# A change to a kernel

A Trainium2 kernel in raw Bass for eight cores. Each change is traced through the code before it is run; then its result is given, and at the end why.

## The inputs

From the reference program:

~~~python
D_MODEL = 1024
BATCH = 1
SEQ = 1024
DEPTH = 1
N_META = 16
D_RNN = 1280
LRU_BLOCKS = 10
LRU_BLOCK = D_RNN // LRU_BLOCKS
CONV_WIDTH = 4
LRU_C = 8.0
N_HEADS = 8
HEAD_DIM = 128
KV_RANK = 256
IDX_HEADS = 8
IDX_DIM = 64
TOPK_MAX = 256
Q_BLOCK = 128
D_FF = 4 * D_MODEL
DEEPNORM_ALPHA = (2.0 * DEPTH) ** 0.25
DEEPNORM_BETA = (8.0 * DEPTH) ** -0.25
LN_EPS = 1e-5
NEG_INF = -1e30
IN_SPLITS = (D_RNN, D_RNN, N_HEADS * HEAD_DIM, KV_RANK, IDX_HEADS * IDX_DIM, IDX_DIM, IDX_HEADS, D_MODEL, D_MODEL)
D_IN = sum(IN_SPLITS)
kernel_name = "hybrid_rglru_dsa_gated_deepnorm"
_drawn_inputs = setup_inputs
def setup_inputs(seed: int = 0) -> dict:
    key = jax.random.key(seed)
    ks = jax.random.split(key, 32)
    f32 = jnp.float32
    def nrm(k, shape, scale):
        return jax.random.normal(k, shape, f32) * scale
    u = jax.random.uniform(ks[10], (DEPTH, D_RNN), f32, 0.9, 0.999)
    a0 = u ** (1.0 / LRU_C)
    lam = jnp.log(a0) - jnp.log1p(-a0)
    return {
        "x": nrm(ks[0], (BATCH, SEQ, D_MODEL), 1.0),
        "meta_tokens": nrm(ks[1], (N_META, D_MODEL), 1.0),
        "ln_in_g": 1.0 + nrm(ks[2], (D_MODEL,), 0.02),
        "ln_in_b": nrm(ks[3], (D_MODEL,), 0.02),
        "w_in": nrm(ks[4], (DEPTH, D_MODEL, D_IN), D_MODEL ** -0.5),
        "conv_w": nrm(ks[5], (DEPTH, CONV_WIDTH, D_RNN), CONV_WIDTH ** -0.5),
        "conv_b": nrm(ks[6], (DEPTH, D_RNN), 0.02),
        "w_rg_a": nrm(ks[7], (DEPTH, LRU_BLOCKS, LRU_BLOCK, LRU_BLOCK), LRU_BLOCK ** -0.5),
        "b_rg_a": nrm(ks[8], (DEPTH, D_RNN), 0.02),
        "w_rg_x": nrm(ks[9], (DEPTH, LRU_BLOCKS, LRU_BLOCK, LRU_BLOCK), LRU_BLOCK ** -0.5),
        "b_rg_x": nrm(ks[11], (DEPTH, D_RNN), 0.02),
        "lru_lambda": lam,
        "kv_norm_g": 1.0 + nrm(ks[12], (DEPTH, KV_RANK), 0.02),
        "w_uk": nrm(ks[13], (DEPTH, N_HEADS, KV_RANK, HEAD_DIM), KV_RANK ** -0.5),
        "w_uv": nrm(ks[14], (DEPTH, N_HEADS, KV_RANK, HEAD_DIM), KV_RANK ** -0.5),
        "w_branch_a": nrm(ks[15], (DEPTH, D_RNN, D_MODEL), D_RNN ** -0.5),
        "w_branch_b": nrm(ks[16], (DEPTH, N_HEADS * HEAD_DIM, D_MODEL), (N_HEADS * HEAD_DIM) ** -0.5),
        "w_out": nrm(ks[17], (DEPTH, D_MODEL, D_MODEL), D_MODEL ** -0.5 * DEEPNORM_BETA),
        "ln1_g": 1.0 + nrm(ks[18], (DEPTH, D_MODEL), 0.02),
        "ln1_b": nrm(ks[19], (DEPTH, D_MODEL), 0.02),
        "w_up": nrm(ks[20], (DEPTH, D_MODEL, D_FF), D_MODEL ** -0.5),
        "b_up": nrm(ks[21], (DEPTH, D_FF), 0.02),
        "w_down": nrm(ks[22], (DEPTH, D_FF, D_MODEL), D_FF ** -0.5 * DEEPNORM_BETA),
        "b_down": nrm(ks[23], (DEPTH, D_MODEL), 0.02),
        "ln2_g": 1.0 + nrm(ks[24], (DEPTH, D_MODEL), 0.02),
        "ln2_b": nrm(ks[25], (DEPTH, D_MODEL), 0.02),
    }
def setup_inputs(seed=0):
    import zlib
    import numpy as np
    out = dict(_drawn_inputs(seed))
    spreads = {}
    factors = {'meta_tokens': 3.285,
     'conv_b': 2.818,
     'b_rg_a': 200.0,
     'b_rg_x': 64.0,
     'kv_norm_g': 8.0,
     'ln1_g': 2.785,
     'ln1_b': 2.688,
     'b_up': 4.592,
     'b_down': 19.037,
     'ln2_g': 23.186,
     'ln2_b': 22.849,
     'w_rg_a': 3.266}
    for name, (base, spread) in spreads.items():
        noise = np.random.default_rng([zlib.crc32(name.encode()), seed]).standard_normal(out[name].shape)
        drawn = base * np.exp(spread * noise) if base else spread * noise
        out[name] = __import__('jax').numpy.asarray(drawn.astype(out[name].dtype))
    for name, factor in factors.items():
        out[name] = (out[name] * factor).astype(out[name].dtype)
    return out
~~~

## The kernel

This version passes the check below. Parts that the changes do not touch are left out, as marked.

~~~python
from contextlib import ExitStack
import concourse.bass as bass
from concourse import mybir
F32 = mybir.dt.float32
F32R = mybir.dt.float32r
I32 = mybir.dt.int32
BF16 = mybir.dt.bfloat16
ALU = mybir.AluOpType
ACT = mybir.ActivationFunctionType
CORES = 8
P = 128
D = 1024
KC = D // P
S = 1024
META = 16
T = S + META
# ... lines 17 to 19 left out
NB = D_RNN // P
# ... lines 21 to 25 left out
N_KV = RANK + IDX_DIM + IDX_HEADS
TOPK = 256
D_FF = 4096
HALF = 512
# ... lines 30 to 34 left out
SCALE = float(P) ** -0.5
# ... lines 36 to 40 left out
N_IN = NT + 2
# ... lines 42 to 48 left out
GATE_AT = KC * P
UNITS = [("qidx", i, UNIT) for i in range(2)] + [("kv", i, KC // 2 * N_KV) for i in range(2)]
UNITS += [("q", i, UNIT) for i in range(4)] + [("g", i, UNIT) for i in range(5)]
FIRST_LRU = len(UNITS)
UNITS += [("lru", b, (KC * P if b < NB else 0) + (2 * P if b >= 2 else 0)) for b in range(NB + 2)]
# ... lines 54 to 58 left out
UNIT_OF = {(name, i): u for u, (name, i, _) in enumerate(UNITS)}
# ... lines 60 to 65 left out
EARLY_UNITS = [u for u, (name, _, _) in enumerate(UNITS) if name in ("qidx", "q", "g")]
TAIL_SLOTS = [0, 1] + [H_FIRST + s for s in range(H_SLOTS)]
TAIL_CYCLE = TAIL_SLOTS[:4] + [E_SLOTS - 1] + TAIL_SLOTS[4:]
def slot_of(u):
    name, i, _ = UNITS[u]
# ... lines 71 to 79 left out
LRU_SPLIT = KC * P
HIGH_ROWS = 3
IS_SPLIT = [name == "kv" or (name == "lru" and i < NB) for name, i, _ in UNITS[:FIRST_TAIL]]
POOL_LOW = [(name, i) in (("kv", 0), ("lru", 0)) for name, i, _ in UNITS[:FIRST_TAIL]]
ACC_UNITS = {"q0": ("q", 0, 2), "q1": ("q", 2, 2), "g0": ("g", 0, 2), "g1": ("g", 2, 2), "g2": ("g", 4, 1),
# ... lines 85 to 92 left out
def tail_jobs():
# ... lines 94 to 98 left out
    jobs += [fill.pop(0), ("late", "drive", NB - 2)]
    for s in range(NT + 3):
        jobs += [("score", s, 0)] if s < NT else []
        jobs += [("late", "state", NB - 2)] if s == 0 else []
        jobs += [fill.pop(0)] if fill else []
# ... lines 104 to 118 left out
JOBS = tail_jobs()
TAIL_SPLIT = [UNIT_OF[n, i] for n, i, _ in UNITS[FIRST_TAIL:] if n in ("ba", "bb", "wo", "up", "dn")]
ACC_JOBS = [n for n, j in enumerate(JOBS) if j[0] == "acc"]
# ... lines 122 to 128 left out
ROUND_OF = [sum(j[0] == "turn" for j in JOBS[:n]) for n in range(len(JOBS))]
# ... lines 130 to 142 left out
def key_chunk(j):
    return (0, META) if j == 0 else (META + P * (j - 1), P)
def f32(ap):
    return ap.bitcast(F32)
def r32(ap):
    return ap.bitcast(F32R)
def refine_rsqrt(dve, var, sd, rs, tmp):
    dve.reciprocal(rs, sd)
    dve.drain()
    dve.scalar_tensor_tensor(out=tmp, in0=rs, scalar=rs, in1=var, op0=ALU.mult, op1=ALU.mult)
    dve.drain()
    dve.tensor_scalar(tmp, tmp, -0.5, 1.5, ALU.mult, ALU.add)
    dve.drain()
    dve.tensor_tensor(rs, rs, tmp, ALU.mult)
    dve.drain()
PARAMS = ("conv0", "conv1", "conv2", "conv3", "conv_b", "b_a", "b_x", "lam")
# ... lines 159 to 165 stand in the diff
        return es.enter_context(nc.sbuf_tensor(name, shape, dt))
    def sem(name):
        return nc.alloc_semaphore(name=name)
    ident = sb("ident", [P, P])
    unit_row = sb("unit_row", [P, NT, HEADS, OWN], BF16)
    par = sb("par", [P, len(PARAMS), NB])
    rate = sb("rate", [P, NB])
    lam_tmp = sb("lam_tmp", [P, 6, NB])
    lam_unit = sb("lam_unit", [P, NB], I32)
    core_id = sb("core_id", [1, 1], I32)
    qpos = sb("qpos", [P, 1])
    widx = sb("widx", [P, IDX_HEADS])
    w_widx = sb("w_widx", [P, KC, IDX_HEADS])
    pick = sb("pick", [P, BIAS_ROWS], F32R)
    eps = sb("eps", [P, 1])
    warm = sb("warm", [P, 1])
    zeros = sb("zeros", [P, KC, TP - T])
    stats = sb("stats", [P, N_IN, 2, 6])
    mv = sb("mv", [P, N_IN + 2, 2])
    var, sd, scale, tmp = (sb(n, [P, N_IN + 2]) for n in ("var", "sd", "scale", "tmp"))
    x_sum, x_shift, x_ssq = (sb(n, [P, N_IN]) for n in ("x_sum", "x_shift", "x_ssq"))
    k_stats = sb("k_stats", [P, 6])
    k_mv = sb("k_mv", [P, CHUNKS, 2])
    c_ms = sb("c_ms", [P, CHUNKS])
    kv_sd = sb("kv_sd", [P, CHUNKS, 2])
# ... lines 191 to 197 stand in the diff
        at = -(-nc.sbuf_base // 32) * 32
        sb(name, [P, columns])
        return at
    def at_columns(name, base, first, columns, dt=F32):
        return nc.alloc_sbuf_tensor_at(name, [P, columns], dt, offset=base + 4 * first)[:, :]
    B = PAD + TP + 1
    ht = region("ht_region", 2 * KC * TP)
    work = region("work_region", 9 * B)
    lru_at = region("lru_region", 4 * KC // 2 * N_KV + KC * P + 2 * P + KC * P)
    early_at = region("early_region", E_SLOTS * UNIT + 2 * B - UNIT)
    gate_at = region("gate_region", 2 * 2 * P)
    hTo_at = region("hTo_region", 2 * D)
    q_at = region("q_region", D + D_RNN)
    hTo_whole = at_columns("hTo_whole", hTo_at, 0, D).rearrange("p (c n) -> p c n", c=KC)
    x_junk = at_columns("x_junk", hTo_at, D, D)
    x1, res = at_columns("x1", hTo_at, 0, D), at_columns("res", hTo_at, D, D)
    select_at = region("select_region", T + T // 2)
    ctok_at = region("ctok_region", CHUNKS * RANK)
    hsel_at = region("hsel_region", NB * P)
# ... lines 217 to 222 stand in the diff
    land += [at_columns(f"land{KV_FIRST + s}", lru_at, KVW * s, KVW) for s in range(2)]
    land += [at_columns(f"land{G_FIRST + s}", gate_at, 2 * P * s, 2 * P) for s in range(2)]
    split_low_at = {X_FIRST + s: at_columns(f"x_low{s}", lru_at, x_first[s], KC * P, F32R) for s in range(X_SLOTS)}
    split_high_at = {X_FIRST + s: at_columns(f"x_high{s}", lru_at, x_first[s] + XW, KC * P, F32R) for s in range(X_SLOTS)}
    split_low_at.update({KV_FIRST + s: at_columns(f"kv_low{s}", lru_at, KVW * s, KVW, F32R) for s in range(2)})
    split_high_at.update({KV_FIRST + s: at_columns(f"kv_high{s}", lru_at, KVW * (2 + s), KVW, F32R) for s in range(2)})
    tail_high_row = [at_columns(f"tail_high{m}", lru_at, x_first[(m + 1) % X_SLOTS], UNIT, F32R) for m in range(HIGH_ROWS)]
    tail_low = {s: at_columns(f"tail_low{s}", early_at, UNIT * s, UNIT, F32R) for s in range(E_SLOTS)}
    tail_low.update({H_FIRST + s: at_columns(f"tail_low{H_FIRST + s}", ht, UNIT * s, UNIT, F32R) for s in range(H_SLOTS)})
    ctok = at_columns("ctok", ctok_at, 0, CHUNKS * RANK).rearrange("p (j r) -> p j r", j=CHUNKS)
    hsel = at_columns("hsel", hsel_at, 0, NB * P).rearrange("p (b n) -> p b n", b=NB)
    hT = [t.rearrange("p (c t) -> p c t", c=KC) for t in (
        at_columns(f"hT{p}", ht, KC * TP * p, KC * TP, F32R) for p in range(2))]
    xin = [at_columns(f"xin{n}", work, D * n, D) for n in range(X_RING)]
    shift_in = at_columns("shift_in", work, D * X_RING, D)
    kT2 = [at_columns(f"kT2_{p}", work, D * (X_RING + 1) + T * p, T, F32R) for p in range(2)]
    k_tok = at_columns("k_tok", work, D * (X_RING + 1) + 2 * T, P)
    qs = at_columns("qs", work, D * (X_RING + 1) + 2 * T + P, IDX_HEADS * P, F32R).rearrange("p (h n) -> p h n", h=IDX_HEADS)
    relu = [at_columns(f"relu{n}", work, T * n, T) for n in range(2)]
    cbias = at_columns("cbias", work, 2 * T, T)
    scores = at_columns("scores", select_at, 0, T)
    q_tok = at_columns("q_tok", select_at, 0, IDX_HEADS * P).rearrange("p (h n) -> p h n", h=IDX_HEADS)
    sq_out = at_columns("sq_out", select_at, T, RANK)
    junk = nc.alloc_sbuf_tensor_at("junk", [P, T], BF16, offset=select_at + 4 * T)[:, :]
# ... lines 247 to 250 left out
    conv_last = at_columns("conv_last", lru_at, x_first[2], TP)
# ... lines 252 to 256 left out
    at = H_SLOTS * UNIT
    lat = at_columns("lat", ht, at, UNIT).rearrange("p (r k h j) -> p r k h j", r=RC, k=NT, h=HEADS)
    x1T = [at_columns(f"x1T{p}", ht, at + D * p, D, F32R).rearrange("p (c n) -> p c n", c=KC) for p in range(2)]
# ... lines 260 to 273 left out
    at = RC * TP
    prob = [at_columns(f"prob{n}", work, at + B * n, TP) for n in range(2)]
    order = at_columns("order", lru_at, x_first[1], T)
    at += 2 * B
    pT = [at_columns(f"pT{n}", work, at + CHUNKS * P * n, CHUNKS * P).rearrange("p (j n) -> p j n", j=CHUNKS)
          for n in range(2)]
    hs = [at_columns(f"hs{p}", at, 0, NB * P, F32R).rearrange("p (b n) -> p b n", b=NB)
          for p, at in enumerate((select_at, hsel_at))]
    mixed = at_columns("mixed", work, 4 * D, D)
    ff = [at_columns(f"ff{n}", work, 8 * D + HALF * n, HALF) for n in range(2)]
    mixT = [at_columns(f"mixT{p}", work, D * p, D, F32R).rearrange("p (c n) -> p c n", c=KC) for p in range(2)]
    ffT = [at_columns(f"ffT{p}", work, D_FF * p, D_FF, F32R).rearrange("p (c n) -> p c n", c=D_FF // P) for p in range(2)]
    ln2_g = at_columns("ln2_g", ctok_at, D, D)
    ln2_b = at_columns("ln2_b", hsel_at, 0, D)
    ps = es.enter_context(nc.psum_tensor("ps", [P, 8, HALF], F32))
    def turned_input(n):
        return ps[:, 2 * (n % 2):2 * (n % 2) + 2, :].rearrange("p b (c n) -> p (b c) n", c=4)[:, :, 0:ROWS[n]]
    ps_qidx = ps[:, 6, :]
    ps_key = ps[:, 7, :]
    ps_early = ps[:, 6, :]
    def ps_kv(j):
        return ps[0:key_chunk(j)[1], 4 + j % 2, :]
    ps_x = ps[:, 0:3, 0:THIRD]
    ps_gate = ps[:, 3:6, 0:THIRD]
    def thirds(ap):
        return ap.rearrange("p (c n) -> p c n", c=3)
    def ps_turn(m):
        return ps[:, (0 if m < EARLY_ROUNDS else 3) + m % 2, :]
    def ps_score(k):
        n, w = score_pieces(k)
        return ps[:, 0:n, 0:w]
    ps_weigh = ps[:, 5, 0:RANK]
    x_loaded = [sem(f"x_loaded{n}") for n in range(N_IN)]
    par_loaded, gain_loaded, shift_loaded, kv_g_loaded, pos_loaded, core_loaded = (sem(n) for n in (
        "par_loaded", "gain_loaded", "shift_loaded", "kv_g_loaded", "pos_loaded", "core_loaded"))
    u_loaded = [sem(f"u_loaded{s}") for s in range(SLOTS)]
    u_high, u_low_dve, u_low_pool, u_used = (sem(n) for n in ("u_high", "u_low_dve", "u_low_pool", "u_used"))
    id0, id_ready, zeroed, eps_ready, rows_ready = (sem(n) for n in (
        "id0", "id_ready", "zeroed", "eps_ready", "rows_ready"))
    lam_neg, lam_exp, lam_plus, lam_log, rate_ready = (sem(n) for n in (
        "lam_neg", "lam_exp", "lam_plus", "lam_log", "rate_ready"))
    var_ready, sd_ready, h_ready, h_turned, h_high, h_low = (sem(n) for n in (
        "var_ready", "sd_ready", "h_ready", "h_turned", "h_high", "h_low"))
    qidx_high, qidx_low, k_turned, qs_ready, k_high, k_low = (sem(n) for n in (
        "qidx_high", "qidx_low", "k_turned", "qs_ready", "k_high", "k_low"))
    kv_done, kv_squared, kv_var, kv_sd_ready, k_ready, widx_done, widx_ready = (sem(n) for n in (
        "kv_done", "kv_squared", "kv_var", "kv_sd_ready", "k_ready", "widx_done", "widx_ready"))
    cbias_ready, logits, relu_ready, summed = (sem(n) for n in ("cbias_ready", "logits", "relu_ready", "summed"))
    (x_done, x_evicted, conv_done, r_done, r_ready, i_done, i_ready, x_gated, decayed,
     folded, root_ready, driven, selected) = (sem(n) for n in (
         "x_done", "x_evicted", "conv_done", "r_done", "r_ready", "i_done", "i_ready", "x_gated", "decayed", "folded", "root_ready", "driven", "selected"))
    mask_ready = sem("mask_ready")
# ... lines 326 to 331 stand in the diff
    acc_by_act, acc_by_dve, turned, t_evicted, g_folded = (sem(n) for n in (
        "acc_by_act", "acc_by_dve", "turned", "t_evicted", "g_folded"))
    scored, biased, exped, inv_ready, weighed, o_ready = (sem(n) for n in (
        "scored", "biased", "exped", "inv_ready", "weighed", "o_ready"))
    late_loaded = {n: sem(n + "_loaded") for n in ("ln1_g", "ln1_b", "mlp_bias", "ln2_g", "ln2_b")}
    mixed_ready, x1_ready, var1, sd1, stored = (sem(n) for n in (
        "mixed_ready", "x1_ready", "var1", "sd1", "stored"))
    def loads_of(u):
        return SLOT[:u + 1].count(SLOT[u])
    def uses_of(u):
        return sum(name not in ("lru", "kv") for name, _, _ in UNITS[:u + 1])
    def wait_slot(eng, u):
        before = [v for v in range(u) if SLOT[v] == SLOT[u]]
        name, i, _ = UNITS[u]
        if name == "lru" and 1 <= i < X_SLOTS:
            eng.wait_ge(kv_done, CHUNKS)
# ... lines 348 to 356 left out
    def wait_low(eng, u):
        count = sum(IS_SPLIT[v] and POOL_LOW[v] == POOL_LOW[u] for v in range(u + 1))
        eng.wait_ge(u_low_pool if POOL_LOW[u] else u_low_dve, count)
# ... lines 360 to 369 left out
    def split_high(act, u):
        wait_loaded(act, u)
        act.activation(high(u), raw(u)[:, 0:split_columns(u)], ACT.Copy).then_inc(u_high, 1)
    def split_low(eng, u):
        eng.wait_ge(u_high, sum(IS_SPLIT[:u + 1]))
# ... lines 375 to 378 left out
    def unit_ahead(n):
        p = ACC_JOBS.index(n) + AHEAD
        if AHEAD + 2 <= p < len(ACC_JOBS):
            _, name, i = JOBS[ACC_JOBS[p]]
            family, first, _ = ACC_UNITS[name]
# ... lines 384 to 386 left out
    def tail_split_high(act, u):
# ... lines 388 to 397 left out
        act.activation(tail_parts(u)[0], raw(u), ACT.Copy).then_inc(tail_high, 1)
# ... lines 399 to 404 left out
    def wait_round(eng, m):
        if ROUNDS[m][0] == "g":
            eng.wait_ge(g_folded, sum(kind == "g" for kind, _ in ROUNDS[:m + 1]))
        elif ROUNDS[m][0] in SPLIT_KINDS:
            eng.wait_ge(x_low, sum(kind in SPLIT_KINDS for kind, _ in ROUNDS[:m + 1]))
        else:
            eng.wait_ge(t_evicted, sum(kind != "g" for kind, _ in ROUNDS[:m + 1]))
# ... lines 412 to 464 left out
    def _(sp):
# ... lines 466 to 496 left out
    def _(pool):
# ... lines 498 to 515 left out
    def _(act):
        def moments(n):
            rows, c = slice(0, ROWS[n]), slice(n, n + 1)
            act.wait_ge(x_loaded[n], 16)
            act.activation(x_junk[rows, :], xin[n % X_RING][rows, :], ACT.Copy, accum_out=x_sum[rows, c])
            act.drain()
            act.activation(x_shift[rows, c], x_sum[rows, c], ACT.Copy, scale=-1.0 / D)
            act.drain()
            act.activation(x_junk[rows, :], xin[n % X_RING][rows, :], ACT.Square, bias=x_shift[rows, c],
                           accum_out=x_ssq[rows, c])
            act.drain()
            act.activation(sd[rows, c], x_ssq[rows, c], ACT.Sqrt, scale=1.0 / D, bias=eps[rows, :]).then_inc(sd_ready, 1)
        def input_high(n):
# ... lines 529 to 532 left out
            act.activation(dst, turned_input(n), ACT.Copy).then_inc(h_high, 1)
        def kv_squares(j):
# ... lines 535 to 538 left out
            act.activation(sq_out[0:n, :], ps_kv(j)[:, 0:RANK], ACT.Square, scale=RANK ** -0.5,
                           accum_out=c_ms[0:n, j:j + 1]).then_inc(kv_squared, 1)
        def kv_roots(j):
# ... lines 542 to 544 left out
            act.activation(kv_sd[0:n, j, 0:1], c_ms[0:n, j:j + 1], ACT.Sqrt, bias=eps[0:n, :])
            act.activation(kv_sd[0:n, j, 1:2], k_mv[0:n, j, 1:2], ACT.Sqrt, bias=eps[0:n, :]).then_inc(kv_sd_ready, 1)
        def key_high(j):
            at, n = key_chunk(j)
            act.wait_ge(k_turned, j + 3)
            act.activation(kT2[0][:, at:at + n], ps_key[:, 0:n], ACT.Copy).then_inc(k_high, 1)
        def query_high():
            act.wait_ge(u_used, uses_of(UNIT_OF["qidx", 1]))
            act.activation(r32(q_tok[:, :, 0:IDX_DIM]), ps_qidx.rearrange("p (h n) -> p h n", h=IDX_HEADS),
                           ACT.Copy).then_inc(qidx_high, 1)
        def query_stack(m):
            act.wait_ge(k_turned, m + 1)
            act.activation(qs[:, 4 * m:4 * m + 4, :], ps_key.rearrange("p (h n) -> p h n", n=P),
                           ACT.Copy).then_inc(qs_ready, 1)
        def early_evict(e):
# ... lines 560 to 564 left out
            act.activation(own[:, HALF * t:HALF * t + w], ps_early[:, 0:w], ACT.Copy).then_inc(early_read, 1)
# ... lines 566 to 569 left out
        for n in range(-LEAD, N_IN + 5):
# ... lines 571 to 580 left out
            if n in (1, 2):
# ... lines 582 to 584 left out
                act.activation(w_widx[:, KC // 2 * i:KC // 2 * i + KC // 2, :], raw(u).rearrange(
                    "p (c n) -> p c n", n=N_KV)[:, :, RANK + IDX_DIM:N_KV], ACT.Copy).then_inc(widx_raw, 1)
# ... lines 587 to 598 left out
        for h in range(IDX_HEADS):
# ... lines 600 to 604 left out
            act.activation(relu[h % 2][:, 0:2 * THIRD].rearrange("p (c n) -> p c n", c=2), ps[:, 3:5, 0:THIRD], ACT.Relu)
            act.activation(relu[h % 2][:, 2 * THIRD:T], ps[:, 5, 0:T - 2 * THIRD], ACT.Relu).then_inc(relu_ready, 1)
        def tail_job(n):
# ... lines 608 to 611 left out
            if kind == "acc" and i == ACC_UNITS[name][2] - 1 and name in ACC_BY_ACT:
                act.wait_ge(u_used, acc_end(name))
                t, src, by = int(name[-1]), ps[:, ACC_BANKS[name][0], :], 1.0
# ... lines 615 to 625 left out
                act.activation(dst, src, func, scale=by).then_inc(acc_by_act, 1)
            elif kind == "turn":
                if name != "g":
# ... lines 629 to 638 left out
                    for src, dst in round_parts(m):
                        last = act.activation(dst, src, ACT.Copy, scale=0.5 if name == "mixed" else 1.0)
                    last.then_inc(t_evicted, 1)
                elif i == 2:
                    act.wait_ge(g_folded, 3)
                    act.wait_ge(mask_ready, 1)
                    act.activation(hs[0], hsel, ACT.Copy).then_inc(hs_high, 1)
                if name == "mixed" and i == 1:
                    act.wait_ge(mixed_ready, 2)
                    act.wait_ge(late_loaded["mlp_bias"], 32)
                    act.activation(bias_pair[0:2 * BIAS_GAP, :], bias_raw[0:2 * BIAS_GAP, :], ACT.Copy).then_inc(bias_high, 1)
                    for const, dst in (("ln1_g", ln1_g), ("ln1_b", ln1_b)):
                        act.dma_start(dst, io[const].partition_broadcast(P)).then_inc(late_loaded[const], 16)
            elif kind == "score":
# ... lines 653 to 659 left out
                act.activation(prob[k % 2][:, 0:pieces * w].rearrange("p (c n) -> p c n", c=pieces), ps_score(k),
                               ACT.Exp, bias=att_bias[:, k:k + 1], scale=SCALE,
                               accum_out=total[:, k:k + 1]).then_inc(exped, 1)
            elif kind == "weigh":
# ... lines 664 to 668 left out
                act.activation(o_row, ps_weigh, ACT.Copy, scale=inv[:, k:k + 1]).then_inc(o_ready, 1)
# ... lines 670 to 680 left out
            return par[:, PARAMS.index(name), b:b + 1]
        def input_copy(b):
            act.wait_ge(x_done, b + 1)
            if b >= 1:
                act.wait_ge(conv_done, b)
            else:
                act.wait_ge(summed, IDX_HEADS)
                act.wait_ge(par_loaded, 16)
            act.activation(thirds(x_pad[:, PAD:PAD + TP]), ps_x, ACT.Copy).then_inc(x_evicted, 1)
            if 3 <= b < NB - 1:
                act.wait_ge(x_gated, b - 2)
            act.drain()
            act.activation(conv_of(b), x_pad[:, PAD:PAD + TP], ACT.Identity, bias=column("conv_b", b),
                           scale=column("conv3", b)).then_inc(conv_begun, 1)
        def input_gate(g):
            act.wait_ge(i_done, g + 1)
# ... lines 697 to 702 stand in the diff
        def decay(g):
            act.wait_ge(r_done, g + 1)
            if g == 0:
                act.wait_ge(rate_ready, 1)
            act.drain()
            act.activation(thirds(r_gate), ps_gate, ACT.Tanh, bias=column("b_a", g), scale=0.5).then_inc(r_ready, 1)
            act.drain()
            if g >= 2:
                act.wait_ge(selected, g - 1)
            half = rate[:, g:g + 1]
            act.activation(a_dec[g % 2], r_gate, ACT.Exp, scale=half, bias=half)
            act.activation(th[g % 2], r_gate, ACT.Tanh, scale=half, bias=half)
            act.drain()
            act.activation(r_gate, a_dec[g % 2], ACT.Square).then_inc(decayed, 1)
        for b in range(NB):
            if b >= 1:
                input_copy(b - 1)
# ... lines 720 to 729 stand in the diff
                act.wait_ge(lam_plus, 1)
                act.activation(lam_tmp[:, 3, :], lam_tmp[:, 2, :], ACT.Ln).then_inc(lam_log, 1)
        input_copy(NB - 1)
        input_gate(NB - 3)
        root(NB - 3)
        decay(NB - 2)
        input_gate(NB - 2)
        tail_job(0)
        tail_job(1)
        root(NB - 2)
        decay(NB - 1)
        for n in range(2, len(JOBS)):
            tail_job(n)
        for e in range(2):
            half = slice(HALF * e, HALF * e + HALF)
# ... lines 745 to 747 left out
    def _(dve):
# ... lines 749 to 751 left out
        for p in range(2):
            last = dve.tensor_copy(hT[p][:, :, T:TP], zeros[:, :, :])
        last.then_inc(zeroed, 1)
        dve.memset(ctok[:, 0, :], 0.0)
        dve.memset(maskb[:, T:TP], NEG)
        def normalise(n):
# ... lines 758 to 762 left out
            dve.scalar_tensor_tensor(out=xin[n % X_RING][rows, :], in0=xin[n % X_RING][rows, :], scalar=x_shift[rows, c],
                                     in1=gain[rows, :], op0=ALU.add, op1=ALU.mult)
            dve.tensor_scalar(var[rows, c], x_ssq[rows, c], 1.0 / D, EPS, ALU.mult, ALU.add)
            dve.drain()
            refine_rsqrt(dve, var[rows, c], sd[rows, c], scale[rows, c], tmp[rows, c])
            out = h_own[:, :] if n == 0 else xin[n % X_RING][rows, :]
            dve.scalar_tensor_tensor(out=out, in0=xin[n % X_RING][rows, :], scalar=scale[rows, c], in1=shift_in[rows, :],
                                     op0=ALU.mult, op1=ALU.add).then_inc(h_ready, 1)
# ... lines 771 to 785 left out
        def key_norm(j):
# ... lines 787 to 792 left out
            dve.scalar_tensor_tensor(out=ctok[0:n, j, :], in0=ps_kv(j)[:, 0:RANK], scalar=kv_rs[0:n, j, 0:1],
                                     in1=kv_g[0:n, :], op0=ALU.mult, op1=ALU.mult)
            if j >= 1:
                dve.wait_ge(k_turned, j + 2)
            for e in range(2):
                last = dve.tensor_scalar(k_tok[0:n, IDX_DIM * e:IDX_DIM * e + IDX_DIM],
                                         ps_kv(j)[:, RANK:RANK + IDX_DIM], k_mv[0:n, j, 0:1], kv_rs[0:n, j, 1:2],
                                         ALU.subtract, ALU.mult)
# ... lines 801 to 806 left out
        for n in range(-LEAD, N_IN + 5):
# ... lines 808 to 817 left out
            if n == 0:
# ... lines 819 to 821 left out
                dve.tensor_tensor(pick[:, :], ident[:, 0:BIAS_ROWS], ident[:, BIAS_GAP:BIAS_GAP + BIAS_ROWS],
                                  ALU.add).then_inc(pick_ready, 1)
            if n == 2:
# ... lines 825 to 827 left out
                dve.tensor_scalar(widx[:, :], ps_key[:, 0:IDX_HEADS], IDX_SCALE, None, ALU.mult).then_inc(widx_ready, 1)
        dve.wait_ge(pos_loaded, 32)
        dve.tensor_scalar(cbias, cbias, qpos[:, 0:1], NEG, ALU.is_gt, ALU.mult)
        dve.drain()
        dve.tensor_copy(maskb[:, 0:T], cbias)
        for h in range(IDX_HEADS):
            dve.wait_ge(relu_ready, h + 1)
            dve.drain()
            dve.scalar_tensor_tensor(out=scores, in0=relu[h % 2], scalar=widx[:, h:h + 1],
                                     in1=cbias if h == 0 else scores, op0=ALU.mult, op1=ALU.add).then_inc(summed, 1)
            if h == IDX_HEADS - 3:
                split_low(dve, UNIT_OF["lru", 1])
        dve.memset(x_pad[:, 0:PAD], 0.0).then_inc(zeroed, 1)
        dve.drain()
        def select_setup():
            dve.tensor_scalar(junk, scores, 0.0, 0.0, ALU.is_ge, ALU.add, accum_out=sel["count"][:, :])
            dve.memset(sel["rank_neg"][:, :], float(T - TOPK + 1))
            dve.memset(sel["rank"][:, :], float(TOPK))
            dve.memset(sel["cand"][:, :], 1 << (KEY_BITS - 1))
            dve.drain()
            dve.tensor_scalar(sel["neg"][:, :], sel["count"][:, :], float(TOPK), None, ALU.is_lt)
            dve.tensor_scalar(sel["sign"][:, :], sel["count"][:, :], float(TOPK), None, ALU.is_ge)
            dve.drain()
# ... lines 851 to 868 stand in the diff
            dve.tensor_tensor(sel["thr"][:, :], f32(sel["cand"][:, :]), sel["sign"][:, :], ALU.mult)
            dve.tensor_scalar(scores, scores, sel["sign"][:, 0:1], None, ALU.mult)
            dve.drain()
            dve.tensor_scalar(above, scores, sel["thr"][:, 0:1], 0.0, ALU.is_gt, ALU.add, accum_out=sel["count"][:, :])
            dve.drain()
            dve.tensor_scalar(equal, scores, sel["thr"][:, 0:1], None, ALU.is_equal)
            dve.tensor_scalar(sel["left"][:, :], sel["count"][:, :], -1.0, float(TOPK), ALU.mult, ALU.add)
            dve.drain()
        def mask_ties():
            dve.tensor_tensor_scan(order, equal, equal, 0.0, ALU.add, ALU.max)
            dve.drain()
            dve.scalar_tensor_tensor(out=equal, in0=order, scalar=sel["left"][:, 0:1], in1=equal, op0=ALU.is_le,
                                     op1=ALU.mult)
            dve.drain()
        def mask_write():
            dve.tensor_tensor(order, above, equal, ALU.add)
            dve.drain()
            dve.tensor_scalar(order, order, -1.0, -NEG, ALU.add, ALU.mult)
            dve.drain()
            dve.tensor_tensor(maskb[:, 0:T], order, maskb[:, 0:T], ALU.min).then_inc(mask_ready, 1)
# ... lines 889 to 891 left out
        core = dve.value_load(core_id[0:1, 0:1], min_val=0, max_val=CORES - 1)
        def convolve(b):
            dve.wait_ge(conv_begun, b + 1)
            for t in range(PAD):
                if t:
                    dve.drain()
                last = dve.scalar_tensor_tensor(out=conv_of(b), in0=x_pad[:, t:t + TP], scalar=column(f"conv{t}", b),
                                                in1=conv_of(b), op0=ALU.mult, op1=ALU.add)
            last.then_inc(conv_done, 1)
        def drive(g):
            dve.wait_ge(i_ready, g + 1)
            dve.scalar_tensor_tensor(out=i_gate, in0=i_gate, scalar=1.0, in1=conv_of(g), op0=ALU.add,
                                     op1=ALU.mult).then_inc(x_gated, 1)
            dve.drain()
            dve.wait_ge(root_ready, g + 1)
            dve.tensor_tensor(th[g % 2], th[g % 2], i_gate, ALU.mult).then_inc(driven, 1)
            dve.drain()
        def state(g):
            dve.tensor_tensor_scan(hid, a_dec[g % 2], th[g % 2], 0.0, ALU.mult, ALU.add)
            dve.drain()
            rows = hid[:, META:T].rearrange("p (k c j) -> p k c j", k=NT, c=CORES)
            dve.tensor_copy(own_columns(hsel[:, g, :]), rows[:, :, bass.ds(core, 1), :].rearrange(
                "p k c j -> p k (c j)")).then_inc(selected, 1)
        def fold(g):
            dve.wait_ge(decayed, g + 1)
            dve.scalar_tensor_tensor(out=th[g % 2], in0=r_gate, scalar=1.0, in1=th[g % 2], op0=ALU.add,
                                     op1=ALU.mult).then_inc(folded, 1)
        def finish_norm(v, rows, gain_of, shift_of, out):
# ... lines 920 to 925 left out
            dve.tensor_tensor(var[:, c], mv[:, N_IN + v, 1:2], eps[:, :], ALU.add).then_inc(var1, 1)
            dve.wait_ge(late_loaded[gain_of[0]], 16)
            dve.scalar_tensor_tensor(out=rows, in0=rows, scalar=mv[:, N_IN + v, 0:1], in1=gain_of[1], op0=ALU.subtract,
                                     op1=ALU.mult)
            dve.wait_ge(sd1, v + 1)
            refine_rsqrt(dve, var[:, c], sd[:, c], scale[:, c], tmp[:, c])
            dve.wait_ge(late_loaded[shift_of[0]], 16)
            for e in range(2):
                half = slice(HALF * e, HALF * e + HALF)
                dve.scalar_tensor_tensor(out=out[:, half], in0=rows[:, half], scalar=scale[:, c], in1=shift_of[1][:, half],
                                         op0=ALU.mult, op1=ALU.add).then_inc(x1_ready, 1)
        def two_banks(ap):
            return ap.rearrange("p (b n) -> p b n", b=2)
        def tail_job(n):
# ... lines 940 to 943 left out
            if kind == "acc" and i == ACC_UNITS[name][2] - 1 and name in ACC_BY_DVE:
                dve.wait_ge(u_used, acc_end(name))
                banks = ps[:, ACC_BANKS[name][0]:ACC_BANKS[name][-1] + 1, :]
                if name == "ba":
                    dve.wait_ge(acc_by_act, ACC_BY_ACT.index("ga1") + 1)
                    dve.scalar_tensor_tensor(out=two_banks(y_a), in0=two_banks(tanh_a), scalar=1.0, in1=banks, op0=ALU.add,
                                             op1=ALU.mult).then_inc(acc_by_dve, 1)
                elif name == "bb":
                    dve.wait_ge(acc_by_act, ACC_BY_ACT.index("gb1") + 1)
                    for e in range(2):
                        half = slice(HALF * e, HALF * e + HALF)
                        last = dve.scalar_tensor_tensor(out=mixed[:, half], in0=tanh_b[:, half], scalar=1.0,
                                                        in1=banks[:, e, :], op0=ALU.add, op1=ALU.mult)
# ... lines 957 to 959 left out
                        dve.tensor_tensor(mixed[:, half], mixed[:, half], y_a[:, half], ALU.add).then_inc(mixed_ready, 1)
                elif name == "wo":
                    dve.scalar_tensor_tensor(out=two_banks(res), in0=two_banks(h_own[:, :]), scalar=ALPHA, in1=banks,
                                             op0=ALU.mult, op1=ALU.add).then_inc(acc_by_dve, 1)
                    dve.drain()
                    finish_norm(0, res, ("ln1_g", ln1_g), ("ln1_b", ln1_b), x1)
                elif name == "dn":
                    dve.scalar_tensor_tensor(out=two_banks(res), in0=two_banks(x1), scalar=ALPHA, in1=banks,
                                             op0=ALU.mult, op1=ALU.add).then_inc(acc_by_dve, 1)
                    dve.drain()
                    finish_norm(1, res, ("ln2_g", ln2_g), ("ln2_b", ln2_b), x1)
            elif kind == "turn":
                if name == "g":
# ... lines 973 to 976 left out
                    dve.tensor_tensor(own, src, own, ALU.mult).then_inc(g_folded, 1)
# ... lines 978 to 980 left out
                elif name in SPLIT_KINDS:
                    (src, hi), (_, lo) = round_parts(m, 0)[0], round_parts(m, 1)[0]
                    dve.wait_ge(t_evicted, sum(kind != "g" for kind, _ in ROUNDS[:m + 1]))
                    dve.scalar_tensor_tensor(out=lo, in0=src, scalar=0.5 if name == "mixed" else 1.0, in1=f32(hi),
                                             op0=ALU.mult, op1=ALU.subtract).then_inc(x_low, 1)
# ... lines 986 to 990 left out
                elif name == "c" and i == 0:
                    dve.tensor_copy(cT[:, :, T:TP], zeros[:, 0:RC, :]).then_inc(zeroed, 1)
            elif kind == "score":
# ... lines 994 to 997 left out
                dve.tensor_scalar(att_bias[:, k:k + 1], top[:, k:k + 1], -SCALE, None, ALU.mult).then_inc(biased, 1)
# ... lines 999 to 1009 left out
        def decay_rate():
            dve.wait_ge(par_loaded, 16)
            lam = par[:, PARAMS.index("lam"), :]
            dve.tensor_scalar(lam_tmp[:, 5, :], lam, -1.0, None, ALU.mult)
# ... lines 1014 to 1016 left out
            dve.tensor_scalar(lam_tmp[:, 2, :], lam_tmp[:, 1, :], 1.0, None, ALU.add).then_inc(lam_plus, 1)
            dve.wait_ge(lam_log, 1)
            dve.tensor_scalar(lam_tmp[:, 4, :], lam_tmp[:, 2, :], -1.0, 1e-30, ALU.add, ALU.max)
            dve.tensor_scalar(lam_unit[:, :], lam_tmp[:, 2, :], 1.0, None, ALU.is_equal)
            dve.drain()
            dve.reciprocal(lam_tmp[:, 2, :], lam_tmp[:, 4, :])
            dve.drain()
            dve.tensor_tensor(lam_tmp[:, 2, :], lam_tmp[:, 2, :], lam_tmp[:, 1, :], ALU.mult)
            dve.drain()
            dve.tensor_tensor(lam_tmp[:, 3, :], lam_tmp[:, 3, :], lam_tmp[:, 2, :], ALU.mult)
            dve.drain()
            dve.copy_predicated(lam_tmp[:, 3, :], lam_unit[:, :], lam_tmp[:, 1, :])
            dve.drain()
            dve.scalar_tensor_tensor(out=lam_tmp[:, 3, :], in0=lam_tmp[:, 5, :], scalar=0.0, in1=lam_tmp[:, 3, :],
                                     op0=ALU.max, op1=ALU.add)
            dve.drain()
            dve.tensor_scalar(rate[:, :], lam_tmp[:, 3, :], -4.0, None, ALU.mult)
# ... lines 1034 to 1059 stand in the diff
        for n in range(len(JOBS)):
            tail_job(n)
    @block.tensor
    def _(pe):
        def product(out, stationary, moving, start, stop):
            for n_pass, (a, b) in enumerate(PASSES):
                last = pe.matmul(out, stationary[a], moving[b], start=start and n_pass == 0, stop=stop and n_pass == 2)
            return last
        def turn_input(n):
            rows = ROWS[n]
            src = h_own[:, :] if n == 0 else xin[n % X_RING][0:rows, :]
            pe.wait_ge(h_ready, n + 1)
            if n == 2:
                pe.wait_ge(h_high, 1)
            elif n > 2:
                pe.wait_ge(h_low, n - 2)
            for c in range(KC):
                last = pe.transpose(turned_input(n)[:, c, :], src[:, P * c:P * c + P], ident[0:rows, 0:rows])
            last.then_inc(h_turned, 1)
        def index_queries():
            pe.wait_ge(h_high, 1)
            w = IDX_HEADS * IDX_DIM // 2
            for i in range(2):
                u = UNIT_OF["qidx", i]
                wait_loaded(pe, u)
                for c in range(KC):
                    last = pe.matmul(ps_qidx[:, w * i:w * i + w], hTo_whole[:, c, :], raw(u)[:, w * c:w * c + w],
                                     start=c == 0, stop=c == KC - 1)
                last.then_inc(u_used, 1)
        def kv_unit(c, cols):
            hi, lo = unit("kv", c // (KC // 2))
            at = N_KV * (c % (KC // 2))
            return [x[:, at + cols.start:at + cols.stop] for x in (hi, lo)]
        def keys(j):
# ... lines 1094 to 1100 left out
            for c in range(KC):
                last = product(ps_kv(j)[:, 0:RANK + IDX_DIM], [hT[p][:, c, at:at + n] for p in range(2)],
                               kv_unit(c, slice(0, RANK + IDX_DIM)), c == 0, c == KC - 1)
            last.then_inc(kv_done, 1)
        def index_weights():
            pe.wait_ge(widx_raw, 2)
            for c in range(KC):
                last = pe.matmul(ps_key[:, 0:IDX_HEADS], hTo_whole[:, c, :], w_widx[:, c, :], start=c == 0, stop=c == KC - 1)
            last.then_inc(widx_done, 1)
        def early_part(e):
# ... lines 1111 to 1118 left out
            n, w = (KC // 2, HALF) if parts == 2 else (KC, HALF // 2)
            for c in range(n):
                last = pe.matmul(ps_early[:, 0:w], hTo_whole[:, n * i + c, :], raw(u)[:, w * c:w * c + w],
                                 start=n * i + c == 0, stop=n * i + c == KC - 1)
# ... lines 1123 to 1140 left out
        def recurrent_input(b, c):
            w = [x[:, P * c:P * c + P] for x in unit("lru", b)]
            for n_pass, (wa, xb) in enumerate(PASSES):
                for q in range(3):
                    last = pe.matmul(ps[:, q, 0:THIRD], w[wa], hT[xb][:, c, THIRD * q:THIRD * q + THIRD],
                                     start=c == 0 and n_pass == 0, stop=c == KC - 1 and n_pass == 2)
# ... lines 1147 to 1169 left out
        def logits_of(h):
# ... lines 1171 to 1174 left out
            for p in range(2):
                for c in range(3):
                    w = min(THIRD, T - THIRD * c)
                    last = pe.matmul(ps[:, 3 + c, 0:w], qs[:, h, :], kT2[p][:, THIRD * c:THIRD * c + w],
                                     start=p == 0, stop=p == 1)
            last.then_inc(logits, 1)
        def gate(g, which):
            at = (GATE_AT if g + 2 < NB else 0) + P * which
            w = raw(UNIT_OF["lru", g + 2])[:, at:at + P]
            for q in range(3):
                last = pe.matmul(ps[:, 3 + q, 0:THIRD], w, conv_of(g)[:, THIRD * q:THIRD * q + THIRD],
                                 start=True, stop=True)
            return last
        def input_half(b, half):
            for c in range(KC // 2 * half, KC // 2 * half + KC // 2):
                if b > 0 or c >= EARLY_CHUNKS:
                    last = recurrent_input(b, c)
                if b == 0:
                    logits_of(c)
            return last
        def add_bias(bank, row):
            pe.matmul(ps[:, bank, :], pick[0:2 * BIAS_GAP, row:row + 1].broadcast_to([2 * BIAS_GAP, P]),
                      bias_pair[0:2 * BIAS_GAP, :], start=True, stop=False)
        def wide(name, i):
            family, first, parts = ACC_UNITS[name]
            if name == "ga0" and i == 0:
                pe.wait_ge(early_read, len(EARLY_ACCS))
            n, w = (KC // 2, HALF) if parts == 2 else (KC, HALF // 2)
            if family == "up" and i == 0:
                add_bias(ACC_BANKS[name][0], first // 2)
            u = UNIT_OF[family, first + i]
            out = ps[:, ACC_BANKS[name][0], 0:w]
            for c in range(n):
                k = n * i + c
                start, stop = k == 0 and family != "up", k == KC - 1
                if u in TAIL_SPLIT:
                    last = product(out, [x1T[p][:, k, :] for p in range(2)],
                                   [y[:, w * c:w * c + w] for y in tail_parts(u)], start, stop)
                else:
                    last = pe.matmul(out, hTo_whole[:, k, :], raw(u)[:, w * c:w * c + w], start=start, stop=stop)
            return last
        def long(name, i):
            family, first, parts = ACC_UNITS[name]
            x = {"ba": hs, "bb": oT, "wo": mixT, "dn": ffT}[name]
            if name == "dn" and i == 0:
                for q in range(2):
                    add_bias(6 + q, D_FF // HALF + q)
            u = UNIT_OF[family, first + i]
            for c in range(2):
                k = 2 * i + c
                for q in range(2):
                    at = D * c + HALF * q
                    last = product(ps[:, 6 + q, :], [x[p][:, k, :] for p in range(2)],
# ... lines 1228 to 1390 left out
def layout(inputs):
# ... lines 1392 to 1394 left out
    start = [sum(widths[:n]) for n in range(len(widths) + 1)]
# ... lines 1396 to 1426 left out
    return {
# ... lines 1428 to 1433 left out
        "key_pos": np.arange(T, dtype=np.float32),
# ... lines 1435 to 1443 left out
    for core in range(CORES):
# ... lines 1445 to 1455 left out
~~~

## The check

Each version is built for the chip and then run in the instruction-level simulator with its race detector on. The run must end, and the outputs must be finite and agree with the reference within bounds. A version can fail by a data race, a semaphore race, a deadlock, NaN or inf, wrong values, a read of memory that it has not written, or a refusal by the build. The simulator fills memory that was never written with NaN and refuses most reads of bytes that still belong to an earlier tile.

## Change 1, to the kernel above

~~~diff
--- before.py
+++ after.py
@@ -159,7 +159,10 @@
 EARLY_CHUNKS = 2
 EARLY_ROUNDS = 11
 KEY_BITS = 31
-BITS = [0, 3, 4] + [3 - n % 2 for n in range(NB - 4)] + [0]
+BITS = [0, 3, 4] + [1] * (NB - 4) + [0]
+FIRST_SIGNS = 2
+SIGNS = 2 * (NB - 1 - FIRST_SIGNS) + 1
+TINY = 2.0 ** -126
 def build_program(nc, io):
     es = ExitStack()
     def sb(name, shape, dt=F32):
@@ -191,7 +194,8 @@
     kv_rs = sb("kv_rs", [P, CHUNKS, 2])
     top, att_bias, total, inv = (sb(n, [P, NT]) for n in ("top", "att_bias", "total", "inv"))
     sel = {n: sb("sel_" + n, [P, 1], I32 if n in ("cand", "neg", "less") else F32)
-           for n in ("count", "rank", "rank_neg", "sign", "thr", "left", "cand", "neg", "less")}
+           for n in ("count", "rank", "rank_neg", "sign", "thr", "left", "cand", "neg", "less", "balance", "rank_sign",
+                     "next")}
     h_own = sb("h_own", [P, D])
     maskb = sb("maskb", [P, TP], BF16)
     def region(name, columns):
@@ -217,6 +221,7 @@
     KVW = KC // 2 * N_KV
     XW = KC * P + 2 * P
     x_first = [4 * KVW, 0, XW + KC * P]
+    signs = nc.alloc_sbuf_tensor_at("signs", [P, T], BF16, offset=lru_at + 4 * 2 * (XW + KC * P))[:, :]
     land = [at_columns(f"land{s}", early_at, UNIT * s, UNIT) for s in range(E_SLOTS)]
     land += [at_columns(f"land{H_FIRST + s}", ht, UNIT * s, UNIT) for s in range(H_SLOTS)]
     land += [at_columns(f"land{X_FIRST + s}", lru_at, x_first[s], XW) for s in range(X_SLOTS)]
@@ -326,6 +331,7 @@
     tail_high, tail_lowered, x_low, hs_high, hs_low = (sem(n) for n in (
         "tail_high", "tail_lowered", "x_low", "hs_high", "hs_low"))
     conv_begun = sem("conv_begun")
+    sign_asked, sign_counted = sem("sign_asked"), sem("sign_counted")
     widx_raw, early_read, g_ready = (sem(n) for n in ("widx_raw", "early_read", "g_ready"))
     bias_zeroed, bias_high, bias_ready, pick_ready = (sem(n) for n in (
         "bias_zeroed", "bias_high", "bias_ready", "pick_ready"))
@@ -697,6 +703,10 @@
             if g >= 1:
                 act.wait_ge(driven, g)
             act.activation(thirds(i_gate), ps_gate, ACT.Tanh, bias=column("b_x", g), scale=0.5).then_inc(i_ready, 1)
+        def count_signs(n):
+            act.wait_ge(sign_asked, n + 1)
+            act.activation(signs, scores, ACT.Sign, bias=f32(sel["cand"][:, 0:1]),
+                           scale=-1.0, accum_out=sel["balance"][:, :]).then_inc(sign_counted, 1)
         def root(g):
             act.wait_ge(folded, g + 1)
             act.activation(th[g % 2], th[g % 2], ACT.Sqrt, scale=-0.25).then_inc(root_ready, 1)
@@ -720,10 +730,14 @@
             if b >= 3:
                 input_gate(b - 3)
                 root(b - 3)
+            if b > FIRST_SIGNS:
+                count_signs(2 * (b - 1 - FIRST_SIGNS) + 1)
             if b + 2 < NB:
                 split_high(act, UNIT_OF["lru", b + 2])
             if b >= 2:
                 decay(b - 2)
+            if b >= FIRST_SIGNS:
+                count_signs(2 * (b - FIRST_SIGNS))
             if b == 1:
                 act.wait_ge(lam_neg, 1)
                 act.activation(lam_tmp[:, 1, :], lam_tmp[:, 0, :], ACT.Exp).then_inc(lam_exp, 1)
@@ -851,18 +865,47 @@
             dve.copy_predicated(sel["rank"][:, :], sel["neg"][:, :], sel["rank_neg"][:, :])
             dve.tensor_scalar(sel["sign"][:, :], sel["sign"][:, :], 2.0, -1.0, ALU.mult, ALU.add)
             dve.drain()
+            dve.tensor_scalar(sel["rank_sign"][:, :], sel["rank"][:, :], -2.0, float(T), ALU.mult, ALU.add)
+            dve.drain()
             dve.tensor_scalar(scores, scores, sel["sign"][:, 0:1], None, ALU.mult)
             dve.drain()
         bits_left = [1 << e for e in range(KEY_BITS)]
-        def select_bit():
+        def next_candidate(bit):
+            dve.drain()
+            last = dve.scalar_tensor_tensor(out=sel["cand"][:, :], in0=sel["cand"][:, :], scalar=bit >> 1,
+                                            in1=sel["less"][:, :], op0=ALU.bitwise_xor, op1=ALU.bitwise_xor)
+            dve.drain()
+            return last
+        def select_bit(ask=False):
             bit = bits_left.pop()
             dve.tensor_scalar(junk, scores, f32(sel["cand"][:, 0:1]), 0.0, ALU.is_ge, ALU.add,
                               accum_out=sel["count"][:, :])
             dve.drain()
             dve.tensor_scalar(sel["less"][:, :], sel["count"][:, :], sel["rank"][:, 0:1], float(bit), ALU.is_lt, ALU.mult)
-            dve.drain()
-            dve.scalar_tensor_tensor(out=sel["cand"][:, :], in0=sel["cand"][:, :], scalar=bit >> 1, in1=sel["less"][:, :],
-                                     op0=ALU.bitwise_xor, op1=ALU.bitwise_xor)
+            last = next_candidate(bit)
+            if ask:
+                last.then_inc(sign_asked, 1)
+        def sign_bit(n, ask=False):
+            bit = bits_left.pop()
+            dve.wait_ge(sign_counted, n + 1)
+            dve.tensor_scalar(sel["less"][:, :], sel["balance"][:, :], sel["rank_sign"][:, 0:1], float(bit), ALU.is_gt,
+                              ALU.mult)
+            last = next_candidate(bit)
+            if ask:
+                last.then_inc(sign_asked, 1)
+        def settle():
+            cand, above_it = f32(sel["cand"][:, :]), sel["next"][:, :]
+            dve.scalar_tensor_tensor(out=cand, in0=cand, scalar=TINY, in1=cand, op0=ALU.is_ge, op1=ALU.mult)
+            dve.drain()
+            dve.scalar_tensor_tensor(out=above_it, in0=cand, scalar=0.75 * 2.0 ** -23, in1=cand, op0=ALU.mult, op1=ALU.add)
+            dve.drain()
+            dve.tensor_scalar(above_it, above_it, TINY, None, ALU.max)
+            dve.drain()
+            dve.tensor_scalar(junk, scores, above_it, 0.0, ALU.is_ge, ALU.add, accum_out=sel["count"][:, :])
+            dve.drain()
+            dve.tensor_scalar(sel["neg"][:, :], sel["count"][:, :], sel["rank"][:, 0:1], None, ALU.is_ge)
+            dve.drain()
+            dve.copy_predicated(cand, sel["neg"][:, :], above_it)
             dve.drain()
         above, equal = junk, scores
         def mask_above():
@@ -1034,26 +1077,33 @@
             first, last = PARAMS.index("b_a"), PARAMS.index("b_x")
             dve.tensor_scalar(par[:, first:last + 1, :], par[:, first:last + 1, :], 0.5, None, ALU.mult).then_inc(rate_ready, 1)
         for b in range(NB):
+            at = 2 * (b - 1 - FIRST_SIGNS)
             if b >= 1:
                 convolve(b - 1)
+            if b > FIRST_SIGNS:
+                sign_bit(at, ask=True)
             if b >= 3:
                 drive(b - 3)
                 state(b - 3)
+            if b > FIRST_SIGNS:
+                sign_bit(at + 1, ask=b == NB - 1)
             if 1 <= b < NB - 1:
                 split_low(dve, UNIT_OF["lru", b + 1])
             if b == 1:
                 decay_rate()
                 select_setup()
-            for _ in range(BITS[b]):
-                select_bit()
+            for n in range(BITS[b]):
+                select_bit(ask=b >= FIRST_SIGNS and n == BITS[b] - 1)
             if b >= 2:
                 fold(b - 2)
         convolve(NB - 1)
+        sign_bit(SIGNS - 1)
         drive(NB - 3)
         state(NB - 3)
         fold(NB - 2)
-        for _ in range(KEY_BITS - sum(BITS)):
+        for _ in range(KEY_BITS - sum(BITS) - SIGNS):
             select_bit()
+        settle()
         mask_above()
         mask_ties()
         mask_write()
~~~

### Trace

1. The diff, in order.
   - Constants: `BITS`, new `FIRST_SIGNS`, `SIGNS`, `TINY`.
   - `sel` gains `balance`, `rank_sign`, `next`, each [P,1] F32.
   - `signs`: BF16 [P,T] at a fixed offset in the lru region.
   - Semaphores `sign_asked`, `sign_counted`.
   - ScalarE: `count_signs(n)`, called twice per trip of its NB loop.
   - VectorE: `rank_sign` in `select_setup`; `next_candidate`, `select_bit(ask)`, `sign_bit`, `settle`; the NB loop and its tail are re-ordered around them.
   - No PSUM bank and no DMA changes.

2. Bit total. NB = 10. `BITS` is [0,3,4,1,1,1,1,1,1,0], sum 13. `SIGNS` = 2*(9-2)+1 = 15. The tail loop runs 31-13-15 = 3 times. All 31 entries of `bits_left` are popped exactly once.

3. Where does `signs` lie? XW = 1280 and KVW = 4*328 = 1312, so `x_first` = [5248, 0, 2304]. The offset is 2*(1280+1024) = 4608 columns, and T BF16 values are 2080 B, or 520 columns: 4608 to 5128. X slot 1 with its high part ends at 2304, slot 2 at 4608, and slot 0 begins at 5248. `order` is 0 to 1040; `conv_last` starts at 2304 and is TP wide. The tail high rows start at 0, 2304 and 5248. None of these meets `signs`. `kv_high1`, 3936 to 5248, does.

4. Can a `kv_high1` reader still be live? ScalarE first runs `count_signs(0)` at b = 2, after `input_copy(1)` waited for `x_done` 2. PE matmuls complete in program order, as the Trainium skill's TensorE page states, and the key products that read the kv high parts come first; loading of X slots 1 and 2 also waits for `kv_done`. VectorE's read for the low part precedes those products through `wait_low`. The overlap is ordered. Lines 247 to 250 and 252 to 256 are left out, so any tensor placed there cannot be checked.

5. Semaphore counts. At b = 2 VectorE runs four `select_bit`s, the last with ask: `sign_asked` = 1; ScalarE's `count_signs(0)` waits for 1. At b = 3, at = 0: `sign_bit(0, ask=True)` waits for counted 1 and makes asked 2; `count_signs(1)` waits for 2; `sign_bit(1)` waits for counted 2; the single `select_bit` makes asked 3; `count_signs(2)` waits for 3. At b = 6, at = 6: asked 8 for `count_signs(7)`, then 9 for `count_signs(8)`. At b = 9, at = 12: asked 14 for `count_signs(13)`. Since `BITS[9]` is 0, `sign_bit(13, ask=True)` supplies 15 for `count_signs(14)`. After the loop `sign_bit(14)` waits for counted 15. Each semaphore has one incrementing engine, and the counts agree.

6. Is there a cycle in the new interleaving? ScalarE trip b: `input_copy(b-1)`, `input_gate(b-3)`, `root(b-3)`, count at+1, `split_high`, `decay(b-2)`, count at+2. VectorE trip b: `convolve(b-1)`, `sign_bit(at)`, `drive(b-3)`, `state(b-3)`, `sign_bit(at+1)`, `split_low`, `select_bit`, `fold(b-2)`. The `input_copy` needs `x_gated` b-3, from the previous trip's drive. `root(b-3)` needs `fold(b-3)`, at the end of the previous VectorE trip. Count at+1 needs only `convolve(b-1)` and `sign_bit(at)`, whose input was counted a trip earlier. `drive(b-3)` needs `i_ready` and `root_ready`, both ahead of count at+1.

7. Continuing: `split_low` of unit b+1 needs `split_high` from ScalarE trip b-1. `decay(b-2)` needs `r_done`, whose weights product needs `conv_done` from VectorE trip b's start, already past; and `selected`, b-3, earlier. `fold(b-2)` follows `decay(b-2)`. In the tail, `decay(NB-2)` waits for `selected` 7, given by `state(6)` at b = 9, and `input_gate(NB-2)` waits for `driven` 8 from `drive(7)`, which sits behind `sign_bit(14)`, and ScalarE counted 14 within the loop. PE's gate and input sequence is partly left out, but it receives no new wait. No cycle follows.

8. Are the shared words ordered? `scores` is last scaled in `select_setup` and drained before the first ask. The ask rides on the write of `cand`. `last.then_inc` is attached after a drain has been emitted, but to the write itself, which fires on its completion. VectorE next writes `cand` only after the `sign_counted` wait. Between an ask and that wait it runs fold, convolve, drive, state, none touching `cand` or `balance`. ScalarE rewrites `balance` only after a later ask, which follows VectorE's read and a drain. `scores` is overwritten by `mask_above`, behind `sign_bit(14)`.

9. `signs` is written 15 times by ScalarE and read by nobody; each rewrite follows an ask that waited for the previous count. `rank_sign` reads `rank` one drain after `copy_predicated`. `less` is written, then `next_candidate` begins with a drain, replacing the removed one.

10. Is the sign test equivalent? The activation gives sign(cand - score), one fused operation by the skill's ScalarE page. With G above, E equal and L below, `balance` = L-G = T-2G-E. `is_gt` T-2*rank means G+E/2 < rank; the exact test is G+E < rank. They differ only if the candidate equals the rank-th value V and E/2 is too small. The bit is then wrongly cleared.

11. Does that error last? After it every candidate is below V, G >= rank, and both tests keep the bit. The search ends exactly one bit pattern under V. `settle` forms cand + 0.75*2^-23*cand, an addition of 0.75 to just under 1.5 ulp, which rounds to the next float, also across a binade edge. If at least rank scores reach it, `cand` becomes V; if `cand` was V already, fewer do and it stays.

12. Zero and tiny values: `cand` below `TINY` becomes 0 and the next value is raised to `TINY`, so V = `TINY` and V = 0 both come out right, even if subnormals compare as zero. A candidate of inf would need scores at 2^127; the mask value is far below that. Counts to 1040 are exact in fp32 `balance`.

13. Operands: the bias is a [P,1] view of I32 as F32 in SBUF, scale an immediate, as other activations have it; `copy_predicated` has an I32 mask. `next`, `balance` and `count` are all written before being read. Growth is three [P,1] tensors.

14. Weighing. The riskiest new access is ScalarE's read of `cand` and `scores` between VectorE updates. It is closed by the ask on the write and `dve.wait_ge(sign_counted, n + 1)` before the next write. The half-counted tie is closed by `settle`. What remains is the unseen lru placements and the library's Sign function at zero. The forecast is a pass.

Verdict before the run: it passes the check (chance of passing: 85 in 100).

### Result

The version passed the check. It also gave the right result on a Trainium2 chip.

## Why change 1 passed

A near version failed with a data race:

~~~text
RaceCondition: Single-core race (core 0)
READ(sel_rank) without proper synchronization with prior op WRITE(sel_rank) which is DVE instruction #188, but this READ is only synchronized with DVE instructions through #187.
Prior Instruction I-1593 : DVE CopyPredicated out=[dt.float32@sel_rank_set:[[1, 128], [1, 1]]] in=[dt.int32@sel_neg_set:[[1, 128], [1, 1]], dt.float32@sel_rank_neg_set:[[1, 128], [1, 1]]] 
[cut]
~~~

From that version to this one:

~~~diff
--- before.py
+++ after.py
@@ -222,4 +222,5 @@
     XW = KC * P + 2 * P
     x_first = [4 * KVW, 0, XW + KC * P]
+    signs = nc.alloc_sbuf_tensor_at("signs", [P, T], BF16, offset=lru_at + 4 * 2 * (XW + KC * P))[:, :]
     land = [at_columns(f"land{s}", early_at, UNIT * s, UNIT) for s in range(E_SLOTS)]
     land += [at_columns(f"land{H_FIRST + s}", ht, UNIT * s, UNIT) for s in range(H_SLOTS)]
@@ -296,5 +297,4 @@
     ps_key = ps[:, 7, :]
     ps_early = ps[:, 6, :]
-    ps_signs = ps[:, 6:8, :].bitcast(BF16)[:, :, 0:T // 2]
     def ps_kv(j):
         return ps[0:key_chunk(j)[1], 4 + j % 2, :]
@@ -706,5 +706,6 @@
         def count_signs(n):
             act.wait_ge(sign_asked, n + 1)
-            act.activation(sel["balance"][:,:],sel["balance"][:,:],ACT.Copy).then_inc(sign_counted, 1)
+            act.activation(signs, scores, ACT.Sign, bias=f32(sel["cand"][:, 0:1]),
+                           scale=-1.0, accum_out=sel["balance"][:, :]).then_inc(sign_counted, 1)
         def root(g):
             act.wait_ge(folded, g + 1)
@@ -864,4 +865,5 @@
             dve.copy_predicated(sel["rank"][:, :], sel["neg"][:, :], sel["rank_neg"][:, :])
             dve.tensor_scalar(sel["sign"][:, :], sel["sign"][:, :], 2.0, -1.0, ALU.mult, ALU.add)
+            dve.drain()
             dve.tensor_scalar(sel["rank_sign"][:, :], sel["rank"][:, :], -2.0, float(T), ALU.mult, ALU.add)
             dve.drain()
@@ -1248,5 +1250,4 @@
             if name == "ga0" and i == 0:
                 pe.wait_ge(early_read, len(EARLY_ACCS))
-                pe.wait_ge(sign_counted, SIGNS)
             n, w = (KC // 2, HALF) if parts == 2 else (KC, HALF // 2)
             if family == "up" and i == 0:
~~~

The tightest place is `select_setup`. `dve.copy_predicated(sel["rank"][:, :], ...)` writes `rank`, and the new `rank_sign` operation reads it two instructions later. Here the `dve.drain()` after the `sel["sign"]` operation stands between them.

The near version lacks that drain. Its message names the write `CopyPredicated` (DVE instruction #188) and a READ of `sel_rank` synchronized only through #187. The printed part of the message does not name the reader, but in `select_setup` the `rank_sign` `tensor_scalar` is the only operation that reads `rank` between that write and the next drain. The deciding rule comes from the message and the Trainium skill's VectorE page: program order alone does not make a same-engine read-after-write safe. Its PSUM page says that an explicit drain waits for the engine to go idle. `rank_sign` also reads nothing of `sel["sign"]`, so only `rank` is at stake.

Across engines, `last.then_inc(sign_asked, 1)` rides on the write of `cand`, and `dve.wait_ge(sign_counted, n + 1)` precedes the next read of `balance` and write of `cand`. Fifteen asks meet fifteen counts. A half-counted tie leaves the search one bit pattern low, and `settle` raises it.

The near version also differed in a stub `count_signs`, a `ps_signs` view and an extra PE wait for `sign_counted`, but its run stopped at the race, so the effect of these is not shown.

The trace in hindsight. The forecast was right. Step 9 closed the place that broke the near version, "one drain after `copy_predicated`"; steps 5 and 8 closed the handshake, and steps 10 and 11 the tie.

Step 7 is false in "needs `conv_done` from VectorE trip b's start": the gate for b-2 reads `conv_of(b-2)`, and `convolve(b-2)` makes that in trip b-1. The absence of a cycle stands. Step 1 is false in "called twice per trip of its NB loop": ScalarE calls `count_signs` in no trip before b = 2, once at b = 2 and twice in each of the seven trips after it, which gives the 15 that step 5 uses. The other numbers recount correctly, among them 15 signs and 3 final bits.

Steps 3, 4 and 7 rested partly on left-out lines for the lru placements and PE's sequence. The simulator pass settles the placements and the deadlock for its run, and the chip result supports both. Sign's value at an exact tie is not isolated by either run.

To carry over. When a new VectorE operation is placed after existing ones, check that an explicit drain or a covering wait lies between it and VectorE's last write of each operand, even where the operation just before it is unrelated. When a count moves to another engine, match every ask to a count and check what ties do to the comparison.
